# A change to a kernel

A Trainium2 kernel in Tile. Each change is traced through the code before it is run; then its result is given, and at the end why.

## The inputs

From the reference program:

~~~python
D_MODEL = 1024
BATCH = 1
SEQ = 1024
DEPTH = 1
GRID_W = 64
CTX_LEN = 256
D_MIX = D_MODEL
HEAD_DIM = 64
RW_W = D_MIX // 4
RW_H = RW_W // HEAD_DIM
RW_DH = HEAD_DIM
RW_LW = 64
RW_LA = 64
RW_LG = 128
NA_W = D_MIX // 2
NA_H = NA_W // HEAD_DIM
NA_KR = 8
NA_KC = 16
SC_W = D_MIX - RW_W - NA_W
SC_K = 3
PEER_H = 8
PEER_NKEYS = 128
PEER_N = PEER_NKEYS * PEER_NKEYS
PEER_DQ = 256
PEER_TOPK = 16
PEER_CHUNK = 128
NORM_EPS = 1e-6
GN_EPS = 64e-5
NEG_INF = -1e30
IN_SPLITS = (RW_W, RW_W, RW_W, 2 * RW_LW, 2 * RW_LA, RW_LG, NA_W, NA_W, NA_W, SC_W, SC_W, SC_W)
D_IN = sum(IN_SPLITS)
kernel_name = 'hybrid_rwkv7_natten_shortconv_peer_dit'
_drawn_inputs = setup_inputs
def setup_inputs(seed: int = 0) -> dict:
    key = jax.random.key(seed)
    keys = iter(jax.random.split(key, 32))
    nrm = lambda shape, std: std * jax.random.normal(next(keys), shape, jnp.float32)
    L, D = DEPTH, D_MODEL
    return {
        'x': nrm((BATCH, SEQ, D), 1.0),
        'c': nrm((BATCH, D), 1.0),
        'ctx': nrm((BATCH, CTX_LEN, D), 1.0),
        'c_ctx': nrm((D,), 1.0),
        'ada_w': nrm((L, D, 6 * D), 0.5 * D ** -0.5),
        'ada_b': nrm((L, 6 * D), 0.02),
        'norm1_g': 1.0 + nrm((L, D), 0.02),
        'norm2_g': 1.0 + nrm((L, D), 0.02),
        'w_in': nrm((L, D, D_IN), D ** -0.5),
        'rw_w0': jnp.linspace(-5.0, 1.0, RW_W, dtype=jnp.float32) + nrm((L, 2, RW_W), 0.1),
        'rw_w_up': nrm((L, 2, RW_LW, RW_W), 0.5 * RW_LW ** -0.5),
        'rw_a0': nrm((L, 2, RW_W), 0.1),
        'rw_a_up': nrm((L, 2, RW_LA, RW_W), 0.5 * RW_LA ** -0.5),
        'rw_g_up': nrm((L, RW_LG, RW_W), RW_LG ** -0.5),
        'rw_k_k': 0.85 + nrm((L, RW_W), 0.05),
        'rw_k_a': 1.0 + nrm((L, RW_W), 0.05),
        'rw_r_k': nrm((L, RW_H, RW_DH), 0.1),
        'rw_lnx_g': 1.0 + nrm((L, RW_W), 0.02),
        'na_rpb': nrm((L, NA_H, 2 * NA_KR - 1, 2 * NA_KC - 1), 0.1),
        'sc_conv_w': nrm((L, SC_K, SC_W), SC_K ** -0.5),
        'w_out': nrm((L, D_MIX, D), D_MIX ** -0.5),
        'peer_q_w': nrm((L, D, PEER_H * PEER_DQ), D ** -0.5),
        'peer_sub_keys': nrm((L, PEER_H, 2, PEER_NKEYS, PEER_DQ // 2), (PEER_DQ // 2) ** -0.5),
        'peer_u': nrm((L, PEER_N, D), D ** -0.5),
        'peer_v': nrm((L, PEER_N, D), PEER_TOPK ** -0.5),
        'final_g': 1.0 + nrm((D,), 0.02),
    }
def setup_inputs(seed=0):
    import zlib
    import numpy as np
    out = dict(_drawn_inputs(seed))
    spreads = {}
    factors = {'ctx': 2.719,
     'ada_b': 2.822,
     'norm1_g': 6.633,
     'norm2_g': 64.0,
     'rw_w_up': 64.0,
     'rw_a0': 64.0,
     'rw_a_up': 14.946,
     'rw_k_k': 64.0,
     'rw_k_a': 64.0,
     'rw_lnx_g': 64.0,
     'na_rpb': 64.0,
     'final_g': 7.633,
     'c_ctx': 3.387,
     'rw_w0': 8.0,
     'peer_q_w': 3.221,
     'peer_sub_keys': 3.247,
     'peer_u': 3.934,
     'peer_v': 3.206}
    for name, (base, spread) in spreads.items():
        noise = np.random.default_rng([zlib.crc32(name.encode()), seed]).standard_normal(out[name].shape)
        drawn = base * np.exp(spread * noise) if base else spread * noise
        out[name] = jnp.asarray(drawn.astype(out[name].dtype))
    for name, factor in factors.items():
        out[name] = (out[name] * factor).astype(out[name].dtype)
    return out
~~~

## The kernel

This version passes the check below. Parts that the changes do not touch are left out, as marked.

~~~python
import itertools
from contextlib import ExitStack
import numpy as np
import concourse.bass as bass
import concourse.tile as tile
from concourse import mybir
from concourse._compat import with_exitstack
F32 = mybir.dt.float32
F32R = mybir.dt.float32r
BF16 = mybir.dt.bfloat16
I32 = mybir.dt.int32
U32 = mybir.dt.uint32
AF = mybir.ActivationFunctionType
OP = mybir.AluOpType
AX = mybir.AxisListType
P = 128
D = 1024
KD = D // P
TC = 256
TL = 1024
T = TC + TL
TBLK = ((0, 256), (256, 512), (768, 512))
LBLK = ((256, 512), (768, 512))
NCH = T // 64
E05 = float(np.exp(np.float32(-0.5)))
(C_ID, C_ONE, C_BD) = range(3)
(C_S0, C_I0, C_S1, C_I1, C_L16, C_L32, C_STK, C_M16, C_X0, C_X1) = range(10)
NCST = 13
GTILES = (0, 6, 7)
DTILES = (1, 2, 3, 4, 5)
GT, NG = len(GTILES), len(GTILES) * P
TD = len(DTILES) * P
GROUPS = ((0, 256), (256, 512), (768, 256))
DBLK = ((0, 256), (256, 384))
EB, VB = 4, 7
PACE = dict(b1=(80, 60), g1=(30, 60), u=460)
@with_exitstack
def hybrid_kernel(ctx: ExitStack, tc: tile.TileContext, A: dict, out: bass.AP, dbg=None):
    nc = tc.nc
    dbg = dbg or {}
    def tap(name, ap):
        if name in dbg:
            nc.sync.dma_start(dbg[name], ap)
    def pool(name, bufs=1, side="left"):
        return tc.tile_pool(name=name, bufs=bufs, side=side, reuse_waits="tile")
    def ppool(name):
        return tc.tile_pool(name=name, bufs=1, space=bass.MemoryType.PSUM, reuse_waits="tile")
    const = ctx.enter_context(pool("const"))
    dram = ctx.enter_context(tc.tile_pool(name="dram", bufs=1, space=bass.MemoryType.DRAM))
    def cload(name, shape, src):
        t = const.tile(shape, F32, tag=name, name=name)
        nc.sync.dma_start(t, src)
        return t
    d_k = dram.tile([P, 2, T], F32, name="d_k")
    d_kk = dram.tile([P, 2, T], F32, name="d_kk")
    d_r = dram.tile([P, 2, TL], F32, name="d_r")
    d_lw = dram.tile([P, T], F32, name="d_lw")
    d_la = dram.tile([P, T], F32, name="d_la")
    d_gt = dram.tile([P, 2, TL], F32, name="d_gt")
    d_v = dram.tile([T, 256], F32, name="d_v")
    d_q = dram.tile([P, 4, TL], F32, name="d_q")
    d_kn = dram.tile([P, 4, T], F32, name="d_kn")
    d_vn = dram.tile([T, 512], F32, name="d_vn")
    d_y = dram.tile([P, KD, TL], F32, name="d_y")
    d_ys = dram.tile([P, 2, 16, 64], F32, name="d_ys")
    d_x1 = dram.tile([TL, D], F32, name="d_x1")
    d_h2 = dram.tile([NG, D], F32, name="d_h2")
    d_ht = dram.tile([P, KD, P], F32, name="d_ht")
    d_u = dram.tile([P, 2, TL], F32, name="d_u")
    d_zb = dram.tile([P, 2, TL], F32, name="d_zb")
    d_h = dram.tile([P, KD, T], F32, name="d_h")
    d_ge = dram.tile([P * P, TD], F32, name="d_ge")
    d_g = dram.tile([P * P, TD], F32, name="d_g")
    st_w = ExitStack()
    W = [st_w.enter_context(pool("wst", 2, "right"))]
    WT = [W[0], ("w", "wh", "wl"), 2]
    st_n = ExitStack()
    sq = st_n.enter_context(pool("sq", 2, "right"))
    cc = cload("cc", [P, KD, 2], A["cc"])
    crl = W[0].tile([P, D], F32, name="crl", bufs=1)
    crc = sq.tile([P, D], F32, name="crc", bufs=1)
    nc.sync.dma_start(crl, A["c_rows"][:, 0, :])
    nc.sync.dma_start(crc, A["c_rows"][:, 1, :])
    cst2 = cload("cst2", [P, 3, P], A["cst"][:, 0:3, :])
    ident, ones, onbd = cst2[:, 0, :], cst2[:, 1, :], cst2[:, 2, :]
    ab = cload("ab", [P, 48], A["ada_b"])
    n1g = cload("n1g", [P, KD], A["norm1_g"])
    xts = []
    for t0, n in TBLK:
        xts.append(sq.tile([P, KD, n], F32, name=f"xt{t0}", bufs=1))
    nc.sync.dma_start(xts[0], A["xT"][:, :, 0:TC])
    modT = const.tile([P, 48, 2], F32, name="modT")
    epst = {}
    def eps_tile(v):
        if v not in epst:
            epst[v] = const.tile([P, 1], F32, name=f"eps{len(epst)}")
            nc.vector.memset(epst[v], v)
        return epst[v]
    for v_ in (1e-6, 1e-12, 64e-5):
        eps_tile(v_)
    def rsqrt(pl, dst, ms, n, eps, scale, tag, get=None):
        get = get or (lambda nm: pl.tile([P, n], F32, tag=nm, name=nm, bufs=1))
        y, t = get(tag + "y")[:, :n], get(tag + "t")[:, :n]
        nc.scalar.activation(y, ms, AF.Ln, bias=eps_tile(eps), scale=scale)
        nc.scalar.activation(y, y, AF.Exp, scale=-0.5)
        nc.scalar.activation(t, y, AF.Square)
        nc.vector.scalar_tensor_tensor(t, ms, eps / scale, t, op0=OP.add, op1=OP.mult)
        nc.vector.scalar_tensor_tensor(t, t, -0.5 * scale, y, op0=OP.mult, op1=OP.mult)
        nc.vector.scalar_tensor_tensor(dst, y, 1.5, t, op0=OP.mult, op1=OP.add)
    def mm3(ps, lt, rt, start, stop):
        (lh_, ll_), (rh_, rl_) = lt, rt
        nc.tensor.matmul(ps, lh_, rh_, start=start, stop=False)
        nc.tensor.matmul(ps, lh_, rl_, start=False, stop=False)
        nc.tensor.matmul(ps, ll_, rh_, start=False, stop=stop)
    scc = const.tile([P, KD, 2], F32, name="scc")
    nc.scalar.activation(scc, cc, AF.Tanh, scale=0.5)
    nc.vector.tensor_scalar(scc, scc, 0.5, 0.5, op0=OP.mult, op1=OP.add)
    nc.vector.tensor_mul(scc, scc, cc)
    st_p = ExitStack()
    pw1 = st_p.enter_context(ppool("pw1"))
    NBANK = {"ra": 3, "rb": 2, "ch": 1, "pj": 2}
    def drain(gen):
        for _ in gen:
            pass
    def bank(name, tag):
        return pw1.tile([P, 512], F32, tag=tag, name=name, bufs=NBANK[tag])
    HB = {}
    NWB = 2
    def new_h(blk, i):
        for nm in ("hbh", "hbl"):
            HB[nm] = [W[0].tile([P, 512], F32R, tag=f"{nm}{k}", name=f"{nm}{k}_{blk[0]}{i}", bufs=1) for k in range(KD)]
    def split_h(k, x_, n):
        h1 = HB["hbh"][k][:, :n]
        nc.scalar.copy(h1, x_)
        nc.gpsimd.tensor_tensor(HB["hbl"][k][:, :n], x_, h1.bitcast(F32), op=OP.subtract)
    def load_h(t0, n, i):
        new_h((t0, n), i)
        for k2 in range(KD // 2):
            hf = WT[0].tile([P, 2, 512], F32, tag=WT[1][0], name=f"hf{k2}_{t0}{i}", bufs=NWB)[:, :, :n]
            nc.sync.dma_start(hf, d_h[:, 2 * k2:2 * k2 + 2, t0:t0 + n])
            for j in range(2):
                split_h(2 * k2 + j, hf[:, j, :], n)
    def load_w(m):
        w = WT[0].tile([P, KD, P], F32, tag=WT[1][0], name=f"w{m}", bufs=NWB)
        nc.sync.dma_start(w, A["w_in"][:, m])
        return w
    def split_w(w, name):
        wh = WT[0].tile([P, KD, P], F32R, tag=WT[1][1], name=f"wh{name}", bufs=WT[2])
        nc.scalar.copy(wh, w)
        wl = WT[0].tile([P, KD, P], F32R, tag=WT[1][2], name=f"wl{name}", bufs=WT[2])
        nc.vector.tensor_tensor(wl, w, wh.bitcast(F32), op=OP.subtract)
        return wh, wl
    def sumsq(b):
        n = TBLK[b][1]
        ps = bank(f"ss{b}", "pj")[:, :n]
        for k in range(KD):
            x2 = sq.tile([P, 512], F32, tag="x2", name=f"x2_{b}{k}", bufs=3)[:, :n]
            nc.scalar.activation(x2, xts[b][:, k, :], AF.Square)
            nc.tensor.matmul(ps, ones, x2, start=k == 0, stop=k == KD - 1)
        return ps
    def silu_rows(c_, t):
        nc.scalar.activation(t, c_, AF.Tanh, scale=0.5)
        nc.vector.tensor_scalar(t, t, 0.5, 0.5, op0=OP.mult, op1=OP.add)
        nc.vector.tensor_mul(c_, c_, t)
        return c_
    def ada_rows(pl, m, scbs, bufs):
        w = pl.tile([P, 2, D], F32, tag="awT", name=f"awT{m}", bufs=bufs)
        i = m if m < 8 else m - 8
        nc.sync.dma_start(w, A["ada_wT"][i:i + 2].rearrange("a p d -> p a d"))
        for a in range(2):
            for j, scb in enumerate(scbs):
                o_ = pl.tile([P, D], F32, tag="awo", name=f"awo{m}{a}{j}", bufs=2) if j + 1 < len(scbs) else w[:, a, :]
                nc.vector.tensor_tensor_reduce(o_, w[:, a, :], scb, 1.0, 0.0, OP.mult, OP.add, modT[:, m + a, j:j + 1])
    ss = [sumsq(0)]
    scbs = [silu_rows(c_, sq.tile([P, D], F32, tag="awo", name=f"ct{j}", bufs=2)) for j, c_ in enumerate((crl, crc))]
    for m in range(8, 16, 2):
        w = sq.tile([P, 2, KD, P], F32, tag="aw", name=f"aw{m}", bufs=4)
# ... lines 178 to 187 left out
    sc1 = const.tile([P, KD, 2], F32, name="sc1")
    nc.vector.scalar_tensor_tensor(sc1, modT[:, 8:16, :], 1.0,
                                   n1g.unsqueeze(2).to_broadcast([P, KD, 2]), op0=OP.add, op1=OP.mult)
    def normed(b):
        (t0, n), j, x_ = TBLK[b], int(b == 0), xts[b]
        r_ = sq.tile([P, n], F32, name=f"rst{b}", bufs=1)
        rsqrt(sq, r_, ss[b], n, 1e-6, 1.0 / D, f"rn{n}")
        for k in range(KD):
            nc.vector.tensor_mul(x_[:, k, :], x_[:, k, :], r_)
            nc.scalar.activation(x_[:, k, :], x_[:, k, :], AF.Identity, bias=modT[:, k, j:j + 1], scale=sc1[:, k, j:j + 1])
            if b == 0:
                split_h(k, x_[:, k, :], n)
        nc.sync.dma_start(d_h[:, :, t0:t0 + n], x_)
# ... lines 201 to 219 left out
    def proj(m, blk, evac):
        wh, wl = split_w(wpre.pop(0) if wpre else load_w(m), m)
        t0, n = blk
        ps = bank(f"pj{m}_{t0}", "pj")
        for k in range(KD):
            mm3(ps[:, :n], (wh[:, k, :], wl[:, k, :]), (HB["hbh"][k][:, :n], HB["hbl"][k][:, :n]), k == 0, k == KD - 1)
        return evac(ps[:, :n], t0, n)
    def stg(name):
        return W[0].tile([P, 512], F32, tag="stg", name=name, bufs=4)
    def spill(dst, off=0, func=None, scale=1.0):
        def f(ps, t0, n):
            s = stg(f"sg{t0}")[:, :n]
            if func is None and scale == 1.0:
                ev = nc.scalar.copy(s, ps)
            else:
                ev = nc.scalar.activation(s, ps, func or AF.Copy, scale=scale)
            nc.scalar.dma_start(dst[:, t0 - off:t0 - off + n], s)
            return ev
        return f
    def spill_tok(dst, c0):
        def f(ps, t0, n):
            s = stg(f"st{t0}")[:, :n]
            nc.scalar.copy(s, ps)
            pt = bank(f"ptk{c0}{t0}", "pj")
            for j in range(n // P):
                nc.tensor.transpose(pt[:, j * P:(j + 1) * P], s[:, j * P:(j + 1) * P], ident)
            s2 = stg(f"st2{t0}")[:, :n]
            ev = nc.scalar.copy(s2, pt[:, :n])
            nc.scalar.dma_start(dst[t0:t0 + n, c0:c0 + P].rearrange("(j p) c -> p j c", p=P),
                                s2.rearrange("p (j c) -> p j c", c=P))
            return ev
        return f
    def kev(h):
        def f(ps, t0, n):
            s = stg(f"ks{h}{t0}")[:, :n]
            nc.scalar.copy(s, ps)
            nc.scalar.dma_start(d_k[:, h, t0:t0 + n], s)
            s2 = stg(f"k2{h}{t0}")[:, :n]
            nc.scalar.activation(s2, s, AF.Square, scale=kkt[:, h:h + 1])
            pn = bank(f"kn{h}{t0}", "pj")
            nc.tensor.matmul(pn[:, :n], onbd, s2, start=True, stop=True)
            rs = stg(f"kr{h}{t0}")[:, :n]
            rsqrt(W[0], rs, pn[:, :n], n, 1e-12, 1.0, f"kn{n}", stg)
            nc.vector.scalar_tensor_tensor(rs, s, kkt[:, h:h + 1], rs, op0=OP.mult, op1=OP.mult)
            nc.sync.dma_start(d_kk[:, h, t0:t0 + n], rs)
        return f
    def gev(ps, t0, n):
        s = stg(f"sg{t0}")
        nc.scalar.activation(s, ps, AF.Tanh, scale=0.5)
        nc.vector.tensor_scalar(s, s, 0.5, 0.5, op0=OP.mult, op1=OP.add)
        for h in range(2):
            pg = bank(f"pg{h}{t0}", "pj")
            nc.tensor.matmul(pg, gup[:, h * P:(h + 1) * P], s, start=True, stop=True)
            s2 = stg(f"gt{h}{t0}")
            nc.scalar.copy(s2, pg)
            nc.scalar.dma_start(d_gt[:, h, t0 - TC:t0 - TC + n], s2)
    def rwkv_inputs(blk):
        proj(6, blk, spill(d_lw, func=AF.Tanh))
        proj(7, blk, spill(d_la))
        for h in range(2):
            proj(2 + h, blk, kev(h))
            proj(4 + h, blk, spill_tok(d_v, h * P))
        if blk[0]:
            for h in range(2):
                proj(h, blk, spill(d_r[:, h, :], TC))
            proj(8, blk, gev)
    def more_ada(n):
        for m in itertools.islice(left, n):
            w = WT[0].tile([P, D], F32, tag=WT[1][0], name=f"awT{m}", bufs=NWB)
            nc.sync.dma_start(w, A["ada_wT"][m - 8])
            nc.vector.tensor_tensor_reduce(w, w, crl, 1.0, 0.0, OP.mult, OP.add, modT[:, m, 0:1])
    def conv_inputs(blk):
        for i in range(2):
            zc = stg(f"zc{i}{blk[0]}")
            yield proj(23 + i, blk, lambda ps, t0, n, zc=zc: nc.scalar.copy(zc, ps))
            def uev(ps, t0, n, i=i, zc=zc):
                ev = nc.vector.tensor_mul(zc, ps, zc)
                nc.sync.dma_start(d_u[:, i, t0 - TC:t0 - TC + n], zc)
                return ev
            yield proj(25 + i, blk, uev)
            yield proj(21 + i, blk, spill(d_zb[:, i, :], TC))
    def head_inputs(blk, na=0):
        for i in range(4):
            more_ada(na)
            yield proj(13 + i, blk, spill(d_kn[:, i, :]))
            yield proj(17 + i, blk, spill_tok(d_vn, i * P))
            if blk[0]:
                more_ada(na)
                yield proj(9 + i, blk, spill(d_q[:, i, :], TC, scale=0.125))
    rwkv_inputs(TBLK[0])
    st_c = ExitStack()
    cw = st_c.enter_context(pool("cw"))
    cst = cw.tile([P, NCST - 3, P], F32, name="cst")
    nc.sync.dma_start(cst, A["cst"][:, 3:, :])
    zt = cw.tile([P, P], F32, name="zt")
    nc.vector.memset(zt, 0.0)
    wup = cw.tile([P, 4, P], F32, name="wup")
    aup = cw.tile([P, 4, P], F32, name="aup")
    nc.sync.dma_start(wup, A["rw_w_up"])
    nc.sync.dma_start(aup, A["rw_a_up"])
    hb = cw.tile([P, 8], F32, name="hb")
    nc.vector.tensor_scalar_mul(hb[:, 0:4], w0t, 0.5)
    nc.vector.tensor_scalar_mul(hb[:, 4:8], a0t, 0.5)
    d1 = cw.tile([P, 4, 65], F32, name="d1")
# ... lines 324 to 334 left out
    RN = {}
    def rot(name, shape, n):
        if name not in RN:
            ts = [cw.tile(shape, F32, name=f"{name}{i}") for i in range(n)]
            for t in ts:
                nc.vector.memset(t, 0.0)
            RN[name] = [ts, 0]
        r = RN[name]
        r[1] += 1
        return r[0][(r[1] - 1) % n]
    def bdv(t):
        return t.rearrange("p c (a b) -> p c a b", a=2)
    def v4(ap):
        return ap.rearrange("p (c t) -> p c t", t=64)
    def b2(ap):
        return ap.unsqueeze(2).to_broadcast([P, 4, 2, 64])
    dgz = d_g.rearrange("(p a) t -> p (a t)", p=P)
    zfill = []
    SYNC = mybir.DependencyInfo(mybir.DependencyClass.Sync, mybir.DependencyReason.DATA)
    def batch(step, d):
        g = 0 if step == 0 else (step if d == 0 else 5 - step)
        c0, t0, lat = 4 * g, 256 * g, g > 0
        last = g in seen
        if lat:
            seen.add(g)
        if last:
            bo = gp.tile([P, 2, 4], F32, tag="bo", name=f"bo{g}", bufs=2)
            tl = t0 - TC
        S = [None, None]
        Y = gp.tile([P, 8, 16], F32, tag="Y", name=f"Y_{step}{d}", bufs=2)
        E16 = gp.tile([P, 8, 16], F32, tag="E16", name=f"E16_{step}{d}", bufs=2)
        lwt = gp.tile([P, 2, 256], F32, tag="lwt", name=f"lwt{step}{d}", bufs=1)
        nc.sync.dma_start(lwt[:, 0, :], d_lw[:, t0:t0 + 256])
        nc.sync.dma_start(lwt[:, 1, :], d_la[:, t0:t0 + 256])
        for h in range(2):
            ci = 2 * d + h
            def gt(name, shape, bufs=1, h=h):
                return gp.tile(shape, F32, tag=name, name=f"{name}_{step}{d}{h}", bufs=bufs)
# ... lines 373 to 398 left out
            for _ in range(2 if step else 0):
                zs = P * TD // 32
                zi = len(zfill) * zs
                zf = nc.scalar.dma_start(dgz[:, zi:zi + zs].rearrange("p (a b) -> p a b", b=P),
                                       zt.unsqueeze(1).to_broadcast([P, zs // P, P]))
                tc.add_manual_dep(zf.ins, first.ins.name, SYNC, reason="one at a time")
# ... lines 405 to 422 left out
            pe, pi = gt("pe", [P, 4, 65]), gt("pi", [P, 4, 65])
            sl = slice(None, None, 1 if d == 0 else -1)
            fl = lambda t_: t_.rearrange("p c t -> p (c t)")[:, sl]
            nc.vector.tensor_tensor_scan(fl(pe), fl(de), d1, 0.0, OP.mult, OP.add)
            nc.vector.tensor_tensor_scan(fl(pi), fl(di), d1, 0.0, OP.mult, OP.add)
            inc, exc, inv = pe[:, :, 1 - d:65 - d], pe[:, :, d:64 + d], pi[:, :, 1 - d:65 - d]
            tot = pe[:, :, 64:65] if d == 0 else pe[:, :, 0:1]
            nb, kd = v4(gt("x2", [P, 256])), v4(gt("x4", [P, 256]))
            nc.vector.scalar_tensor_tensor(nb, kk, -1.0, at, op0=OP.mult, op1=OP.mult)
# ... lines 432 to 448 left out
            p1, p2 = bank(f"p1_{step}{ci}", "ra"), bank(f"p2_{step}{ci}", "ra")
            o_ = 0 if lat else 64
            for lhs, pp_ in ((bb, p1), (kb, p2)):
                for u in range(4):
# ... lines 453 to 456 left out
            def m4(i):
                return cst[:, i, :].rearrange("p (a b) -> p a b", a=2).unsqueeze(1).to_broadcast([P, 4, 2, 64])
            mS, mI = m4(C_S0 if d == 0 else C_S1), m4(C_I0 if d == 0 else C_I1)
            E, lk = gt("E", [P, 4, P], 3), gt("lk", [P, 4, P])
            bn, gk = gt("bn", [P, 4, 256], 4), gt("gk", [P, 4, P], 4)
            def msk(dst, src, m):
                nc.vector.tensor_mul(bdv(dst), src.unsqueeze(2).to_broadcast([P, 4, 2, 64]), m)
            ex = v4(gt("q", [P, 256]))
            nc.vector.tensor_mul(ex, p1v[:, :, 1, :], cst[:, C_X0 if d == 0 else C_X1, 0:64].unsqueeze(1).to_broadcast([P, 4, 64]))
            nc.vector.tensor_reduce(E16[:, 4 * h:4 * h + 4, :], ex.rearrange("p u (b c) -> p u c b", c=16), op=OP.add, axis=AX.X)
            msk(E, p1v[:, :, 1, :], mS)
# ... lines 468 to 481 left out
            nc.scalar.copy(rx[:, :, P:], ps[:, :256].rearrange("p (c b) -> p c b", c=4))
            S[h] = dict(E=E, bn=bn, gk=gk, kt=kt, rx=rx, krd=krd, vS=vS, gt=gt)
        nc.vector.tensor_copy(Y, id16.unsqueeze(1).to_broadcast([P, 8, 16]))
        yb = gp.tile([P, 8, 16], F32, tag="yb", name=f"yb_{step}{d}", bufs=1)
        for r in (range(15, 0, -1) if d == 0 else range(0, 15)):
            nc.vector.stream_shuffle(yb.rearrange("p a b -> p (a b)"), Y.rearrange("p a b -> p (a b)"),
                                     [16 * (i // 16) + r for i in range(32)])
            nc.vector.tensor_mul(yb, yb, E16[:, :, r:r + 1].to_broadcast([P, 8, 16]))
            nc.vector.tensor_add(Y, Y, yb)
        for h in range(2):
            s, ci = S[h], 2 * d + h
            gt = s["gt"]
            XT = gt("XT", [P, 4, P], 2)
# ... lines 495 to 500 left out
            X = gt("X", [P, 4, P], 2)
# ... lines 502 to 531 left out
        for h in range(2):
            s, ci = S[h], 2 * d + h
            pr = rot("pr", [P, 4, 256], 2)
            na_ = 2 if lat else 1
            for u2 in range(2):
                ps = bank(f"pr_{step}{ci}{u2}", "rb")
# ... lines 538 to 547 left out
            s["pr"] = pr
        ych = bank(f"yc_{step}{d}", "ch") if lat else None
        mch = bank(f"mc_{step}{d}", "rb")
        for i in range(4):
            for h in range(2):
                s, ci = S[h], 2 * d + h
                u = i if d == 0 else 3 - i
                v_, x2_ = s["vS"][:, u, :], s["x12"][:, u, P:]
                M = Mst.get(ci)
                if step < 4 or i < 3:
                    pm = mch[:, h * 256 + u * 64:h * 256 + u * 64 + 64]
                    nc.tensor.matmul(pm, s["kt"][:, u, :], v_, start=True, stop=False)
                    nc.tensor.matmul(pm, s["bn"][:, u, 0:P], x2_, start=False, stop=M is None)
                    if M is not None:
                        nc.tensor.matmul(pm, s["pr"][:, u, 0:P], M, start=False, stop=True)
                    Mn = gp.tile([P, 64], F32, tag=f"M{ci}", name=f"M_{step}{ci}{i}", bufs=2)
                    nc.scalar.copy(Mn, pm)
                    Mst[ci] = Mn
                if lat:
# ... lines 567 to 569 left out
                    nc.tensor.matmul(py, s["pr"][:, u, P:], M, start=False, stop=True)
        if not lat:
            return
        y = gp.tile([P, 2, 4, 64], F32, tag="y", name=f"y{step}{d}", bufs=1)
        src = ych.rearrange("p (h c b) -> p h c b", h=2, c=4)
        if not last:
            nc.scalar.copy(y, src)
            nc.scalar.dma_start(d_ys[:, :, c0 - 4:c0, :], y)
            return
        gs = gp.tile([P, 2, 256], F32, tag="gs", name=f"gs{g}", bufs=1)
# ... lines 580 to 584 left out
        st_ = gp.tile([P, 4, 8], F32, tag="st", name=f"st{g}", bufs=1)
# ... lines 586 to 590 left out
        y2 = gp.tile([P, 4, P], F32, tag="pm", name=f"ysq{g}", bufs=1).rearrange("p c (a b) -> p (c a) b", a=2)
# ... lines 592 to 630 left out
    with pool("cv", 1, "right") as cvp:
        for i in range(2):
            u, zb = cvp.tile([P, TL + 2], F32, tag="cu", name=f"cu{i}"), cvp.tile([P, TL], F32, tag="cz", name=f"cz{i}")
# ... lines 634 to 637 left out
            s_ = cvp.tile([P, TL], F32, tag="cs", name=f"cs{i}")
# ... lines 639 to 643 left out
    def attend(na, qbs, w0, w1, tags, nbuf):
        q0, nq, nk = qbs[0] * P, len(qbs) * P, TC + w1 - w0
        yns = [na.tile([P, 512], F32, tag=f"yn{i}", name=f"yn{qb}", bufs=1) for i, qb in enumerate(qbs)]
        ns = TC + (640 if any(4 <= 2 * qb <= 10 for qb in qbs) else 512)
        for hd in range(8):
            f, half = divmod(hd, 2)
            if not half:
                vN, fs = na.tile([P, nk // P, P], F32, tag="vN", name=f"vN{f}{q0}", bufs=2), slice(f * P, (f + 1) * P)
# ... lines 652 to 654 left out
            kd = na.tile([P, nk], F32, tag="kd", name=f"kd{hd}{q0}", bufs=1)
            kh = na.tile([P, nk], F32R, tag="kh", name=f"kh{hd}{q0}", bufs=nbuf[3])
            qd = na.tile([P, nq], F32, tag="qd", name=f"qd{hd}{q0}", bufs=nbuf[3])
            qs = na.tile([P, nq], F32R, tag="qs", name=f"qs{hd}{q0}", bufs=nbuf[3])
# ... lines 659 to 664 left out
            kl = na.tile([P, nk], F32R, tag="kl", name=f"kl{hd}{q0}", bufs=nbuf[3])
# ... lines 666 to 669 left out
            for i, qb in enumerate(qbs):
                r = 2 * qb
                inner = 4 <= r <= 10
                k0, nw = ((r - 4) * 64, 640) if inner else ((0, 512) if r < 4 else (512, 512))
                if inner:
                    if bin_ is None:
                        bin_ = na.tile([P, 640], F32, tag="bin", name=f"bin{hd}{qb}", bufs=nbuf[2])
                        nc.sync.dma_start(bin_, A["rpbm"][hd].rearrange("p a b -> p (a b)"))
                    bi = bin_
                else:
                    bi = na.tile([P, 512], F32, tag="bi", name=f"bi{hd}{qb}", bufs=2)
# ... lines 681 to 683 left out
                s = na.tile([P, ns], F32, tag="s", name=f"s{hd}{qb}", bufs=nbuf[0])
                m2 = na.tile([P, 8], F32, tag="m2", name=f"m2{hd}{qb}", bufs=3)
# ... lines 686 to 703 left out
                pT = na.tile([P, ns // P, P], F32, tag="pT", name=f"pT{hd}{qb}", bufs=nbuf[1])
                for j0 in range(0, nb_, 4):
                    jn = min(4, nb_ - j0)
                    ps = bank(f"pt{hd}{qb}{j0}", tags[1])
                    for j in range(jn):
                        nc.tensor.transpose(ps[:, j * P:(j + 1) * P], s[:, (j0 + j) * P:(j0 + j + 1) * P], ident)
                    dst = pT[:, j0:j0 + jn, :].rearrange("p a b -> p (a b)")
                    if j0 == 0:
                        nc.scalar.copy(dst, ps[:, :jn * P])
                    else:
                        nc.vector.tensor_copy(dst, ps[:, :jn * P])
                po = bank(f"po{hd}{qb}", tags[2])
                for j in range(nb_):
                    vt_ = j if j < 2 else j + (k0 - w0) // P
                    nc.tensor.matmul(po[:, :64], pT[:, j, :], vN[:, vt_, half * 64:(half + 1) * 64], start=j == 0, stop=j == nb_ - 1)
                yield nc.vector.tensor_scalar_mul(yns[i][:, hd * 64:(hd + 1) * 64], po[:, :64], m2[:, 7:8])
            if half:
                for i0 in range(0, len(qbs), 4):
                    n_ = min(4, len(qbs) - i0)
                    ps = bank(f"yt{f}{q0}{i0}", tags[1])
                    for i in range(n_):
                        nc.tensor.transpose(ps[:, i * P:(i + 1) * P], yns[i0 + i][:, f * P:(f + 1) * P], ident)
                    yt = na.tile([P, 4 * P], F32, tag="yt", name=f"yt{f}{q0}{i0}", bufs=1)[:, :n_ * P]
                    nc.scalar.copy(yt, ps[:, :n_ * P])
                    nc.scalar.dma_start(d_y[:, 2 + f, q0 + i0 * P:q0 + (i0 + n_) * P], yt)
    NEG = -3.0e38
# ... lines 730 to 735 left out
    idx = ip.tile([P, 8, P], I32, name="idx")
    gate = ip.tile([P, 8, P], F32, name="gate")
    sc2 = ip.tile([P, KD], F32, name="sc2")
    nc.vector.scalar_tensor_tensor(sc2, modT[:, 32:40, 0], 1.0, n2g, op0=OP.add, op1=OP.mult)
    tcol = ip.tile([P, 8], F32, name="tcol")
    nc.gpsimd.iota(tcol, pattern=[[P, 8]], base=0, channel_multiplier=1, allow_small_or_imprecise_dtypes=True)
    iota = ip.tile([P, 16], BF16, name="iota")
# ... lines 743 to 745 left out
    def paced(ins):
        if pace[0] is not None:
            tc.add_manual_dep(ins.ins, pace[0].ins.name, SYNC, reason="in step with the products")
        return ins
    def group(gi, tp_, eng):
        f0, n = GROUPS[gi]
        nt = n // P
        x1 = tp_.tile([P, KD, n], F32, tag="x1", name=f"x1_{gi}")
# ... lines 754 to 756 left out
        else:
            ah = tp_.tile([P, KD, n], F32R, tag="ah", name=f"ah{gi}")
            al = tp_.tile([P, KD, n], F32R, tag="al", name=f"al{gi}")
        for k in (2, 3, 4, 6, 7, 0, 1, 5):
            yk = tp_.tile([P, n], F32, tag="yk", name=f"yk{gi}{k}", bufs=3)
# ... lines 762 to 764 left out
        for m in range(KD):
            wh, wl = split(du, A["w_out"][:, m], [P, KD, P], "u", f"wo{gi}{m}", 3, eng)
            ps = bank(f"o{gi}{m}", "rb")[:, :n]
            for i, k in enumerate((2, 3, 4, 6, 7, 0, 1, 5)):
                mm3(ps, (wh[:, k, :], wl[:, k, :]), (ah[:, k, :], al[:, k, :]), i == 0, i == KD - 1)
            yield nc.vector.scalar_tensor_tensor(x1[:, m, :], ps, modT[:, 16 + m, 0:1], x1[:, m, :], op0=OP.mult, op1=OP.add)
        def to_rows(dst, t0, nt):
            for tt in range(nt):
                for q in range(2):
                    ps = bank(f"xt{gi}{tt}{q}", "ra")
                    for j in range(4):
                        nc.tensor.transpose(ps[:, j * P:(j + 1) * P], x1[:, q * 4 + j, tt * P:(tt + 1) * P], ident)
                    xr = tp_.tile([P, 512], F32, tag="xr", name=f"xr{gi}{tt}{q}", bufs=2)
                    nc.scalar.copy(xr, ps)
                    nc.scalar.dma_start(dst[t0 + tt * P:t0 + (tt + 1) * P, q * 512:(q + 1) * 512], xr)
        pq = bank(f"s2{gi}", "ra")[:, :n]
        for k in range(KD):
            x2 = tp_.tile([P, n], F32, tag="yk", name=f"x2n{gi}{k}", bufs=3)
# ... lines 783 to 785 left out
        r2 = tp_.tile([P, n], F32, tag="r2", name=f"r2{gi}")
        rsqrt(tp_, r2, pq, n, 1e-6, 1.0 / D, "rn2", lambda nm: tp_.tile([P, n], F32, tag=f"yk", name=f"{nm}{gi}", bufs=3))
        if gi != 1:
            ah = tp_.tile([P, KD, n], F32R, tag="ah", name=f"hh{gi}")
            al = tp_.tile([P, KD, n], F32R, tag="al", name=f"hl{gi}")
# ... lines 791 to 800 left out
        for hp2 in range(16):
# ... lines 802 to 805 left out
            keys = tp_.tile([P, P], F32, tag="keys", name=f"keys{gi}{hp2}", bufs=2)
            nc.sync.dma_start(keys, A["keysT"][hp2])
            qh = tp_.tile([P, n], F32, tag="qh", name=f"qh{gi}{hp2}", bufs=2)
# ... lines 809 to 812 left out
            so = tp_.tile([P, n], F32, tag="so", name=f"so{gi}{hp2}", bufs=3)
            ev = nc.scalar.copy(so, ps[:, :n])
            for tt in range(nt):
                top_keys(f0 // P + tt, hp2, so[:, tt * P:(tt + 1) * P])
            yield ev
    tops = {}
    def top_keys(tt, hp2, s_):
        if hp2 == 0:
            tops[tt] = (tk.tile([P, 16, 16], F32, tag="tv", name=f"tv{tt}", bufs=6), tk.tile([P, 16, 16], U32, tag="ti", name=f"ti{tt}", bufs=6))
        tv, ti = tops[tt]
        nc.vector.max(tv[:, hp2, 0:8], s_)
        nc.vector.max_index(ti[:, hp2, 0:8], tv[:, hp2, 0:8], s_)
        nc.vector.match_replace(s_, tv[:, hp2, 0:8], s_, NEG)
        nc.vector.max(tv[:, hp2, 8:16], s_)
        nc.vector.max_index(ti[:, hp2, 8:16], tv[:, hp2, 8:16], s_)
    def topk(tt):
        tv, ti = tops[tt]
        tf = tk.tile([P, 8, 2, 16], BF16, tag="tf", name=f"tf{tt}")
# ... lines 831 to 833 left out
        cand = tk.tile([P, 8, 50], F32, tag="cand", name=f"cand{tt}")
        cpos = 0
        for i0, i1 in ((0, 1), (1, 2), (2, 3), (3, 4), (4, 5), (5, 8), (8, 16)):
            ni, nj = i1 - i0, 16 // (i0 + 1) if i0 < 8 else 1
            dst = cand[:, :, cpos:cpos + ni * nj].rearrange("p h (i j) -> p h i j", j=nj)
            nc.vector.tensor_add(dst, a_[:, :, i0:i1].unsqueeze(3).to_broadcast([P, 8, ni, nj]),
                                 b_[:, :, 0:nj].unsqueeze(2).to_broadcast([P, 8, ni, nj]))
            cpos += ni * nj
        ts_ = tk.tile([P, 8, 16], F32, tag="ts", name=f"ts{tt}")
        tpx = tk.tile([P, 8, 16], U32, tag="tpx", name=f"tpx{tt}")
        for h in range(8):
# ... lines 845 to 849 left out
            nc.vector.max_index(tpx[:, h, 8:16], ts_[:, h, 8:16], s_)
            yield
        pf = tk.tile([P, P], BF16, tag="pf", name=f"pf{tt}")
        nc.scalar.copy(pf, tpx.rearrange("p a b -> p (a b)"))
        pb = tk.tile([P, 2, P], BF16, tag="pb", name=f"pb{tt}")
# ... lines 855 to 858 left out
        for s0, w_ in zip(starts[1:], widths[1:]):
            e_ = tk.tile([P, P], BF16, tag="e_", name=f"e{tt}{s0}", bufs=2)
            nc.vector.tensor_scalar(e_, pf, float(s0), None, op0=OP.is_ge)
            nc.vector.scalar_tensor_tensor(pb[:, 1, :], e_, -float(w_), pb[:, 1, :], op0=OP.mult, op1=OP.add)
            nc.vector.tensor_add(pb[:, 0, :], pb[:, 0, :], e_)
        yield
        ij = tk.tile([P, 2, 8, 16], F32, tag="ij", name=f"ij{tt}")
        for s in range(2):
            eq = tk.tile([P, P, 16], BF16, tag="eq", name=f"eq{tt}{s}")
# ... lines 868 to 871 left out
            nc.vector.tensor_reduce(ij[:, s], e4, op=OP.add, axis=AX.X)
            yield
        i_, j_ = (ij[:, s].rearrange("p a b -> p (a b)") for s in range(2))
        if tt in GTILES:
            nc.vector.scalar_tensor_tensor(idx[:, tt, :], i_, 128.0, j_, op0=OP.mult, op1=OP.add)
        else:
            nc.vector.scalar_tensor_tensor(i_, i_, 128.0, j_, op0=OP.mult, op1=OP.add)
            nc.vector.tensor_scalar(idx[:, tt, :], i_, float(TD), tcol[:, DTILES.index(tt):DTILES.index(tt) + 1], op0=OP.mult, op1=OP.add)
# ... lines 880 to 882 left out
        gs = tk.tile([P, 8], F32, tag="gs", name=f"gs{tt}")
# ... lines 884 to 888 left out
    def scatter(tt):
        prev, mine = zfill, []
        for h in range(8):
            cur = []
            for s in range(16 * h, 16 * h + 16):
# ... lines 894 to 899 left out
                for c in prev:
                    tc.add_manual_dep(st.ins, c.ins.name, SYNC, reason="sums of the heads in turn")
                cur.append(st)
                yield
            prev = cur
            mine += cur
        scats.extend(mine)
        last_scat.extend(prev)
    def split(pl, src, shape, tag, name, bufs, eng):
        w = pl.tile(shape, F32, tag=tag, name=name, bufs=2)
        nc.sync.dma_start(w, src)
        wh = pl.tile(shape, F32R, tag=tag + "h", name=name + "h", bufs=bufs)
        nc.scalar.copy(wh, w)
        wl = pl.tile(shape, F32R, tag=tag + "l", name=name + "l", bufs=bufs)
        eng.tensor_tensor(wl, w, wh.bitcast(F32), op=OP.subtract)
        return wh, wl
# ... lines 916 to 920 left out
    WT[:] = du, ("u", "uh", "ul"), 3
    with pool("tp") as tp_:
        drain(group(0, tp_, nc.gpsimd))
    g2b = ex.tile([P, D], F32, name="g2b")
    for q in range(2):
        ps = bank(f"g2{q}", "pj")
        for j in range(4):
            k = q * 4 + j
            dg = ex.tile([P, P], F32, tag="dg", name=f"dgx{k}")
            nc.vector.tensor_scalar_mul(dg, ident, modT[:, 40 + k, 0:1])
            nc.tensor.matmul(ps[:, j * P:(j + 1) * P], ones, dg, start=True, stop=True)
        nc.scalar.copy(g2b[:, q * 512:(q + 1) * 512], ps)
    UVB, AHEAD = 7, 4
    def finish(tt, *parts):
        x1r, fg, acc = (ex.tile([P, D], F32, tag="uv", name=f"{n_}{tt}", bufs=UVB) for n_ in ("x1r", "fg", "fin"))
        nc.sync.dma_start(x1r, d_x1[tt * P:(tt + 1) * P, :])
        nc.sync.dma_start(fg, A["final_g"])
        for q, part in enumerate(parts):
            d_ = slice(q * 512, (q + 1) * 512)
            nc.vector.tensor_mul(acc[:, d_], part, g2b[:, d_])
        nc.vector.tensor_add(acc, acc, x1r)
        sm = ex.tile([P, 2], F32, tag="sm", name=f"sm{tt}", bufs=2)
        nc.scalar.activation(x1r, acc, AF.Square, accum_out=sm[:, 0:1])
        rsqrt(ex, sm[:, 1:2], sm[:, 0:1], 1, 1e-6, 1.0 / D, "fn")
        nc.vector.scalar_tensor_tensor(acc, acc, sm[:, 1:2], fg, op0=OP.mult, op1=OP.mult)
        nc.sync.dma_start(out[tt * P:(tt + 1) * P, :], acc)
    def rows(tab, tt, use):
        q = []
        for s in range(P):
            r = ex.tile([P, D], F32, tag="uv", name=f"r{tab[5:]}{tt}_{s}", bufs=UVB)
            paced(nc.gpsimd.indirect_dma_start(out=r, out_offset=None, in_=A[tab],
                                               in_offset=bass.IndirectOffsetOnAxis(ap=idx[:, tt, s:s + 1], axis=0)))
            q.append(r)
            if len(q) > AHEAD:
                use(s - AHEAD, q.pop(0))
            yield
        for i in range(AHEAD):
            use(P - AHEAD + i, q.pop(0))
    def gathered():
        for i, tt in enumerate(GTILES):
            while tt not in sorted_:
                next(srt)
            h2 = ex.tile([P, D], F32, tag="h2", name=f"h2_{tt}")
            nc.sync.dma_start(h2, d_h2[i * P:(i + 1) * P, :])
            act = ex.tile([P, P], F32, tag="act", name=f"act{tt}", bufs=2)
            yield from rows("peer_u", tt, lambda s, u: nc.vector.tensor_tensor_reduce(
                u, u, h2, 1.0, 0.0, OP.mult, OP.add, act[:, s:s + 1]))
            w = ex.tile([P, P], F32, tag="gw", name=f"gw{tt}", bufs=2)
            nc.scalar.activation(w, act, AF.Gelu_apprx_tanh)
            nc.vector.tensor_mul(w, w, gate[:, tt, :])
            acc = ex.tile([P, D], F32, tag="acc", name=f"acc{tt}")
            def add(s, v):
                if s == 0:
                    nc.vector.tensor_scalar_mul(acc, v, w[:, 0:1])
                else:
                    nc.vector.scalar_tensor_tensor(acc, v, w[:, s:s + 1], acc, op0=OP.mult, op1=OP.add)
            yield from rows("peer_v", tt, add)
            finish(tt, acc[:, :512], acc[:, 512:])
    gat = gathered()
    done = [0]
    def advance(n):
        while done[0] < n:
            done[0] += 1
            next(gat, None)
    def sorts():
        for tt in range(8):
            yield from topk(tt)
            sorted_.append(tt)
            yield
    def chain():
        for tt in DTILES:
            while tt not in sorted_:
                next(srt)
            yield from scatter(tt)
    sorted_, srt, sca = [], sorts(), chain()
    gbase, sdone = [0], [0]
    def beside(gen, n, ng, ns=0, nsort=0, upto=None):
        g0, s0 = gbase[0], sdone[0]
        for i, ins in enumerate(gen):
            pace[0] = ins
            advance(g0 + (i + 1) * ng // n)
            for _ in range(nsort):
                if upto not in sorted_:
                    next(srt)
            while sdone[0] < s0 + (i + 1) * ns // n:
                sdone[0] += 1
                next(sca, None)
        while upto is not None and upto not in sorted_:
            next(srt)
        gbase[0] = g0 + ng
    while 0 not in sorted_:
        next(srt)
    load_h(*TBLK[2], 2)
    def heads():
        hin = head_inputs(TBLK[2])
        for i in range(4):
            yield next(hin)
        with pool("nb1") as na:
            for i, ev in enumerate(attend(na, range(2, 6), 0, 1024, ("ra", "rb", "ch"), (3, 2, 1, 1))):
                yield ev
                if i % 3 == 2:
                    next(hin, None)
    beside(heads(), 36, *PACE["b1"])
    st_w.close()
    hb2 = st_u.enter_context(pool("hb2"))
    hd_["h2"] = [hb2.tile([P, KD, TD], F32R, name=n_) for n_ in ("h2h", "h2l")]
    h2h, h2l = hd_["h2"]
    with pool("tp1", 1, "right") as tp_:
        ht = du.tile([P, KD, P], F32, tag="u", name="ht", bufs=2)
        nc.sync.dma_start(ht, d_ht)
        nc.scalar.copy(h2h[:, :, :P], ht)
        nc.vector.tensor_tensor(h2l[:, :, :P], ht, h2h[:, :, :P].bitcast(F32), op=OP.subtract)
        beside(group(1, tp_, nc.gpsimd), 24, *PACE["g1"])
    n0, s0 = gbase[0], sdone[0]
    def last_tiles():
        with pool("nb", 2, "right") as na:
            yield from attend(na, range(6, 8), 512, 1024, ("ra", "ra", "rb"), (2, 2, 1, 2))
        with pool("tp2", 1, "right") as tp_:
            yield from group(2, tp_, nc.vector)
    rest = last_tiles()
    for e in range(P):
        while sdone[0] < s0 + (e + 1) * (TD - s0 + 24) // P:
            sdone[0] += 1
            next(sca, None)
        next(rest, None)
        for _ in range(2):
            if e > 44:
                next(srt, None)
        advance(n0 + (e + 1) * PACE["u"] // P)
        uh, ul = split(du, A["peer_ut"][e], [P, KD, P], "u", f"du{e}", 3, nc.vector)
        ge = hb2.tile([P, TD], F32, tag="ge", name=f"ge{e}", bufs=3)
        for t0, n in DBLK:
            ps = bank(f"ds{e}_{t0}", "pj")[:, :n]
            for k in range(KD):
                mm3(ps, (uh[:, k, :], ul[:, k, :]), (h2h[:, k, t0:t0 + n], h2l[:, k, t0:t0 + n]), k == 0, k == KD - 1)
            ev = nc.scalar.activation(ge[:, t0:t0 + n], ps, AF.Gelu_apprx_tanh)
        pace[0] = ev
        nc.scalar.dma_start(d_ge[e * P:(e + 1) * P, :], ge)
    drain(sca)
    drain(srt)
    st_u.close()
    st_k.close()
    dn = st_i.enter_context(pool("dn", 1, "right"))
    NT2 = 2 * TD // P
    stay = [bank(f"dp{i}", t) for i, t in enumerate(("ra", "ra", "ra", "rb", "rb", "pj", "pj"))]
    dacc = dn.tile([P, NT2 - len(stay), 512], F32, name="dacc")
    NGRP = P // EB
    for g in range(NGRP):
        ws, vs = [], []
        for j in range(EB):
            e = g * EB + j
            wt = dn.tile([P, TD], F32, tag="dw", name=f"dw{e}", bufs=2)
            nc.sync.dma_start(wt, d_ge[e * P:(e + 1) * P, :])
            gt_ = dn.tile([P, TD], F32, tag="dg", name=f"dgt{e}", bufs=1)
            ld = nc.sync.dma_start(gt_, d_g[e * P:(e + 1) * P, :])
            for c in last_scat:
                tc.add_manual_dep(ld.ins, c.ins.name, SYNC, reason="all gates in place")
            nc.vector.tensor_mul(wt, wt, gt_)
            wh = dn.tile([P, TD], F32R, tag="dwh", name=f"dwh{e}", bufs=VB)
            nc.scalar.copy(wh, wt)
            wl = dn.tile([P, TD], F32R, tag="dwl", name=f"dwl{e}", bufs=VB)
            nc.vector.tensor_tensor(wl, wt, wh.bitcast(F32), op=OP.subtract)
            ws.append((wh, wl))
            vs.append(split(dn, A["peer_v"][e * P:(e + 1) * P, :], [P, D], "v", f"dv{e}", VB, nc.gpsimd))
        def acc_of(i, ps, first, last):
            tt, q = divmod(i, 2)
            c_, d_ = slice(tt * P, (tt + 1) * P), slice(q * 512, (q + 1) * 512)
            for j in range(EB):
                mm3(ps, (ws[j][0][:, c_], ws[j][1][:, c_]), (vs[j][0][:, d_], vs[j][1][:, d_]), first and j == 0, last and j == EB - 1)
        nr, k = NT2 - len(stay), 0
        for r in range(nr):
            ps = bank(f"dq{g}{r}", "ch")
            acc_of(len(stay) + r, ps, True, True)
            if g == 0:
                pace[0] = nc.scalar.copy(dacc[:, r], ps)
            else:
                pace[0] = nc.vector.tensor_add(dacc[:, r], ps, dacc[:, r])
            for i in range(r * len(stay) // nr, (r + 1) * len(stay) // nr):
                acc_of(i, stay[i], g == 0, g == NGRP - 1)
            n1 = n0 + PACE["u"]
            advance(n1 + (g * nr + r + 1) * (GT * 2 * P - n1) // (NGRP * nr - 4))
    advance(10 ** 6)
    for tt in range(TD // P):
        finish(DTILES[tt], *(stay[i] if i < len(stay) else dacc[:, i - len(stay)] for i in (2 * tt, 2 * tt + 1)))
    st_i.close()
    st_p.close()
    tap("yT", d_y)
def layout(inputs):
    f = {k: np.asarray(v) for k, v in inputs.items()}
    c = np.ascontiguousarray
    o = {}
    fm = lambda a: c(a.reshape(-1, P).T)
    o["xT"] = c(np.concatenate([f["ctx"][0], f["x"][0]], 0).T.reshape(KD, P, T).transpose(1, 0, 2))
    o["c_rows"] = c(np.broadcast_to(np.stack([f["c"][0], f["c_ctx"]]), (P, 2, D)))
    o["cc"] = c(np.stack([fm(f["c"][0]), fm(f["c_ctx"])], -1))
    blk = lambda w: c(w.reshape(KD, P, -1, P).transpose(1, 2, 0, 3))
    w = f["ada_w"][0]
    o["ada_w"] = blk(w[:, D:2 * D])
    o["ada_wT"] = c(np.concatenate([w[:, :D], w[:, 2 * D:]], 1).T.reshape(40, P, D))
    o["ada_b"] = fm(f["ada_b"][0])
    o["norm1_g"], o["norm2_g"] = fm(f["norm1_g"][0]), fm(f["norm2_g"][0])
    w = f["w_in"][0]
    o["w_in"] = blk(w)
    o["rw_w0"] = c(f["rw_w0"][0].reshape(4, P).T)
    o["rw_a0"] = c(f["rw_a0"][0].reshape(4, P).T)
    for n in ("rw_w_up", "rw_a_up"):
        u = np.zeros((2, 64, 2, 2, P), np.float32)
        for d in range(2):
            u[d, :, d] = f[n][0, d].reshape(64, 2, P)
        o[n] = c(u.reshape(P, 4, P))
    o["rw_g_up"] = c(f["rw_g_up"][0])
    o["rw_k_k"], o["rw_k_a"] = fm(f["rw_k_k"][0]), fm(f["rw_k_a"][0])
    o["rw_r_k"] = fm(f["rw_r_k"][0].reshape(-1))
    g = f["rw_lnx_g"][0].reshape(2, 2, 64)
    o["rw_lnx_g"] = c(np.repeat(g.transpose(1, 0, 2), 64, axis=0))
    o["sc_conv_w"] = c(f["sc_conv_w"][0].T.reshape(2, P, 3).transpose(1, 0, 2))
    rpb = f["na_rpb"][0]
    ci = np.arange(64)
    lo = np.clip(ci - 8, 0, 48)
    ok = (ci[None, :] >= lo[:, None]) & (ci[None, :] < lo[:, None] + 16)
    dc = np.clip(ci[None, :] - ci[:, None] + 15, 0, 30)
    t = np.where(ok[None, None], rpb[:, :, dc], np.float32(-1e30)).transpose(0, 2, 1, 3)
    b = np.full((8, P, 16, 64), -1e30, np.float32)
    b[:, :64, 0:15] = t
    b[:, 64:, 1:16] = t
    o["rpb"] = b
    m = np.full((8, P, 10, 64), -1e30, np.float32)
    m[:, :64, 0:8] = t[:, :, 3:11]
    m[:, 64:, 1:9] = t[:, :, 3:11]
    o["rpbm"] = m
    o["w_out"] = blk(f["w_out"][0])
    o["q_w"] = blk(f["peer_q_w"][0])
    o["keysT"] = c(f["peer_sub_keys"][0].reshape(16, P, P).transpose(0, 2, 1))
    o["peer_ut"] = c(f["peer_u"][0].T.reshape(KD, P, P, P).transpose(2, 1, 0, 3))
    o["peer_u"], o["peer_v"] = c(f["peer_u"][0]), c(f["peer_v"][0])
    o["final_g"] = c(np.broadcast_to(f["final_g"], (P, D)))
    i, j = np.arange(P)[:, None], np.arange(P)[None, :]
    same = i // 64 == j // 64
    k = np.zeros((P, NCST, P), np.float32)
    tri = {C_S0: i < j, C_I0: i <= j, C_S1: i > j, C_I1: i >= j}
    k[:, C_ID] = i == j
    k[:, C_BD] = same
    for c_, t_ in tri.items():
        k[:, 3 + c_] = same & t_
# ... lines 1165 to 1174 left out
def kernel(**inputs):
    import concourse.bacc as _bacc
    from concourse.bass_utils import run_bass_kernel_spmd as _run
    nc = _bacc.Bacc("TRN2", target_bir_lowering=False, num_devices=1)
    arrays, args = {}, {}
    for name, a in layout(inputs).items():
        arrays[f"in_{name}_dram"] = a
        args[name] = nc.dram_tensor(f"in_{name}_dram", a.shape, mybir.dt.from_np(a.dtype), kind="ExternalInput").ap()
    o = nc.dram_tensor("out_0_dram", (TL, D), F32, kind="ExternalOutput").ap()
# ... lines 1184 to 1188 left out
~~~

## The check

Each version is built for the chip and then run in the instruction-level simulator with its race detector on. The run must end, and the outputs must be finite and agree with the reference within bounds. A version can fail by a data race, a semaphore race, a deadlock, NaN or inf, wrong values, a read of memory that it has not written, or a refusal by the build. The simulator fills memory that was never written with NaN and refuses most reads of bytes that still belong to an earlier tile. Tile gives a tile its slot at its first write; tiles of one tag take their slots in the order in which the code first writes them, while other ready work may be reordered; a deadlock over slots is found when the kernel is built.

## Change 1, to the kernel above

~~~diff
--- before.py
+++ after.py
@@ -33,7 +33,8 @@
 GROUPS = ((0, 256), (256, 512), (768, 256))
 DBLK = ((0, 256), (256, 384))
 EB, VB = 4, 7
-PACE = dict(b1=(80, 60), g1=(30, 60), u=460)
+PACE = dict(b1=(80, 60), g1=(30, 60), u=360)
+REST = (14, 4)
 @with_exitstack
 def hybrid_kernel(ctx: ExitStack, tc: tile.TileContext, A: dict, out: bass.AP, dbg=None):
     nc = tc.nc
@@ -1035,8 +1036,12 @@
     def last_tiles():
         with pool("nb", 2, "right") as na:
             yield from attend(na, range(6, 8), 512, 1024, ("ra", "ra", "rb"), (2, 2, 1, 2))
+        yield from range(REST[0])
         with pool("tp2", 1, "right") as tp_:
-            yield from group(2, tp_, nc.vector)
+            for i, ev in enumerate(group(2, tp_, nc.vector)):
+                yield ev
+                if i == 7:
+                    yield from range(REST[1])
     rest = last_tiles()
     for e in range(P):
         while sdone[0] < s0 + (e + 1) * (TD - s0 + 24) // P:
@@ -1044,7 +1049,7 @@
             next(sca, None)
         next(rest, None)
         for _ in range(2):
-            if e > 44:
+            if len(sorted_) < (8 if e > 42 + sum(REST) else 6):
                 next(srt, None)
         advance(n0 + (e + 1) * PACE["u"] // P)
         uh, ul = split(du, A["peer_ut"][e], [P, KD, P], "u", f"du{e}", 3, nc.vector)
~~~

### Trace

1. Hunks in order.
- `PACE["u"]` 460 to 360, new `REST = (14, 4)`: positions of `advance` on `gat` (tags "uv", "h2", "act", "acc").
- `last_tiles`: 14 idle yields after pool "nb", 4 more after yield 7 of `group(2, ...)` (pool "tp2", banks "ra", "rb").
- The `next(srt, None)` condition goes from `e > 44` to a count on `sorted_`: trace position of `topk(6)`, `topk(7)`, reading `tops[tt]`, writing `idx`, `gate`.

2. Yields of `rest`, one `next(rest, None)` per e, call number e+1. `attend` with two query blocks yields 8 x 2 = 16 times: e = 0..15. `group` yields 8 times in the `w_out` loop and 16 times in the `hp2` loop, 24, as in `beside(group(1, ...), 24, ...)`. Lines of `group` are partly left out; the printed yields agree with that constant. Before: group at e = 16..39, pool closes at e = 40. After: idle e = 16..29, `w_out` yields e = 30..37, idle e = 38..41, norm, `d_h2` rows and hp2 = 0 at e = 42, hp2 = 15 at e = 57, close at e = 58. All within 128 trips, so "tp2" closes before `st_u.close()`.

3. Is `topk(6)` traced before `top_keys` fills `tops[6]`, `tops[7]`? The limit is 6 until `e > 42 + 18 = 60`. `sorts` does `sorted_.append(tt)` then `yield`; on appending 5 the length is 6 and the generator stops before `topk(6)`. The test sits inside `for _ in range(2)`, so the second call is blocked as well. First call into `topk(6)` at e = 61, after e = 57. Closed for this caller.

4. Other callers of `next(srt)`: `chain` asks only for tiles 1..5. `gathered` asks for 6 once tile 0's 256 yields are spent, at call 257. `n0 = 80 + 30 = 110`. Target 110 + (e+1)·360//128: e = 51 gives 110+146 = 256; e = 52 gives 110 + 19080//128 = 110+149 = 259. So call 257 falls at e = 52. Old: 110 + (e+1)·460//128 reaches 257 at e = 40 (147), just after group 2 ended at e = 39. New: at e = 52, `next(rest)` has issued hp2 = 52 − 42 = 10. Suspicion: `topk(6)` is traced with hp2 = 11..15 unwritten.

5. Recheck of the yield count in `rows`: one `yield` per s, 128 per table, none in the tail loop. Tile 0: 128 + 128 = 256; the final `GT * 2 * P` = 768 agrees. Call 256 stops at the yield for s = 127 of "peer_v". Call 257 runs the four tail `use` calls, `finish(0, ...)`, then `while tt not in sorted_: next(srt)` for tt = 6. Does `done` start at 110? `beside` advances to `g0 + ng`: 80, then 110. Yes.

6. Recheck of the group 2 timing. `yield from range(14)` takes calls 17..30 (e = 16..29). Group yields i = 0..7 are calls 31..38 (e = 30..37). `range(4)` is calls 39..42 (e = 38..41). i = 8 (hp2 = 0) is call 43, e = 42, and hp2 = k at e = 42+k. In trip 52 `next(rest)` precedes `advance`, so hp2 = 0..10 are written. The old constants support the count: old group end at e = 39, gather demand at e = 40. An unseen extra yield in `group` could only delay hp2 further.

7. Following it: `top_keys(6, 0, ...)` at e = 42 creates `tv6`, `ti6` of shape [P, 16, 16], so `tops[6]` exists and no lookup fails at trace time. At e = 52 `gathered` drives all of `topk(6)` in one go. The lines of `topk` that read `ti` into `tf` [P, 8, 2, 16] and form `a_`, `b_` from `tv` are left out; the printed `cand` add reads `a_[:, :, i0:i1]` and `b_` over all 8 heads, and `tf` covers 16 x 16 entries. Rows hp2 = 11..15, 5 x 16 x 4 = 320 bytes per partition of each tile, are written at e = 53..57, later in program order, so dependency tracking puts those writes after the read. The tile has its slot, so the build has a tile to read.

8. What those bytes hold: tags "tv", "ti" have `bufs=6`, tiles 0..5 took all six slots, so `tv6` reuses an earlier tile's slot, free after `topk(0)`. The unwritten rows still belong to an earlier tile, and the simulator refuses such a read.

9. Remaining places. Tile 7 is demanded at call 513, beyond `n1 = 470`, and is sorted from e = 61. Earlier sorting of tiles up to 5 at two steps a trip reads `tops[2..5]`, complete after group 1. `d_h2` rows for tile 6 are traced at e = 42, before the load at e = 52. The last phase targets 470 + x·298//92, then `advance(10 ** 6)` drains. Space is unchanged. Slots for `tv7` need `topk(1)` done, which `chain` drives long before e = 42.

10. Weighing: the read of `tv6`/`ti6` rows 11..15 before their writes is fixed by trace order and occurs on every schedule. NaN or a bad gather index would come only after it. A slot deadlock at build is possible but not shown. Forecast: the run stops on a read of another tile's bytes in `topk(6)`.

Verdict before the run: it reads memory that it has not written, or goes out of bounds (chance of passing: 5 in 100).

### Result

The version read memory that it had not written, or went out of bounds.

~~~text
RuntimeError: Attempt to read data for sbuf tensor ti6_19622 (id: 2639) accessed memory that's potentially conflicting with
  - ti0_8881 (line 822, id: 1429)
~~~

## Trying a fix

Steps 4, 6 and 8 already found this fault. The message's `ti6_19622` is `ti6`, read by `topk(6)` when call 257 falls at e = 52; `ti0_8881`, created at line 822, is the earlier tile of tag "ti" whose bytes remain. A repair must trace hp2 = 15 before that call. Rests totalling 12 instead of 18 put it at e = 51.

~~~diff
--- before.py
+++ after.py
@@ -35,5 +35,5 @@
 EB, VB = 4, 7
 PACE = dict(b1=(80, 60), g1=(30, 60), u=360)
-REST = (14, 4)
+REST = (9, 3)
 @with_exitstack
 def hybrid_kernel(ctx: ExitStack, tc: tile.TileContext, A: dict, out: bass.AP, dbg=None):
~~~

The `w_out` yields now fall at e = 25..32 and hp2 = 0..15 at e = 36..51, so `ti6` and `tv6` are complete before call 257 at e = 52. Tile 7 is sorted only from e = 55. No tile or space total changes, and the one-trip margin equals that of the passing version. The remaining risk is a second fault from the shifted sorting or from a left-out line, which looks small. Chance of passing: 88 in 100.

The patched version passed the check.

The run confirms that with rests of 9 and 3 the check passes; the patched version was not run on a chip. It does not show which single count is the largest safe one. The patch cures the fault by moving the key writes ahead of the read, and gives up six of the eighteen idle trips. The demand loop in `gathered` still has no guard of its own, so a cap on `advance` would be another place to mend.

## Why change 1 failed

The rule comes from the code and the message: a read traced before its writes is ordered before them, and the simulator refuses most reads of bytes that still belong to an earlier tile. The limit on `sorted_` guards the main loop's own calls, not the demand made inside `gathered`.

Before the change, the constants alone protected these lines: the last keys came at e = 39 and the demand at e = 40. A chip would be harmed too: by the code, token tile 6 would select experts from tile 0's stale rows (not run).

The trace in hindsight. Step 4 decided it, with the second caller of `next(srt)` inside `gathered`. Steps 5 and 6 hold on both counts. Step 7 rested on left-out lines of `topk` for the read of `ti`; the message confirms that read. Steps 2 and 6 took the yield count of `group` from printed lines and the constant 24, and the patched version, placed by the same count, passed. Step 8 put `tv6` in an earlier tile's slot; the message bears this out for tag "ti". The slot deadlock left open in step 10 did not occur, since the version was built and ran.

To carry over. When pacing constants or idle yields shift interleaved generators, list every caller that can pull the consumer generator forward, including demand loops such as `while tt not in sorted_: next(srt)`, and compare its first read with the producer's last write, by trip number and, within one trip, by the order of the statements.
